# A change to a kernel

A Trainium2 kernel in Tile for eight cores. Each change is traced through the code before it is run; then its result is given, and at the end why.

## The inputs

From the reference program:

~~~python
D_MODEL = 1024
BATCH = 1
SEQ = 1024
DEPTH = 2
GRID_W = 64
CTX_LEN = 256
MIX_WIDTH = D_MODEL
N_MIXERS = 4
GROUP_WIDTH = MIX_WIDTH // N_MIXERS
HEAD_DIM = 64
RWKV_HEADS = GROUP_WIDTH // HEAD_DIM
DECAY_LORA = 64
ICLR_LORA = 64
GATE_LORA = 128
READ_COLS = GATE_LORA + GROUP_WIDTH
STATE_COLS = 2 * GROUP_WIDTH + 2 * DECAY_LORA + 2 * ICLR_LORA
RWKV_COLS = READ_COLS + STATE_COLS
POOL_WINDOWS = (2, 4, 8, 16)
POOL_GROUP_DIM = GROUP_WIDTH // len(POOL_WINDOWS)
FOURIER_GROUPS = 4
FOURIER_GROUP_DIM = GROUP_WIDTH // FOURIER_GROUPS
CONV_WIDTH = 31
N_IN = RWKV_COLS + GROUP_WIDTH + GROUP_WIDTH + 2 * GROUP_WIDTH
D_FF = -(-8 * D_MODEL // (3 * 256)) * 256
RMS_EPS = 1e-6
GN_EPS = 64e-5
LN_EPS = 1e-5
POS_BASE = 10000.0
kernel_name = 'hybrid_rwkv7_pool_fnet_conformer_dit'
~~~

The reference program's inputs, by name, type and shape, before any split over the cores:

~~~text
x: bfloat16 [1, 1024, 1024]
c: bfloat16 [1, 1024]
ctx: bfloat16 [1, 256, 1024]
c_ctx: bfloat16 [1024]
w_mod: bfloat16 [2, 1024, 6144]
b_mod: bfloat16 [2, 6144]
norm1_g: bfloat16 [2, 1024]
norm2_g: bfloat16 [2, 1024]
w_in: bfloat16 [2, 1024, 2176]
w_out: bfloat16 [2, 1024, 1024]
rwkv_mu_prev: bfloat16 [2, 1152]
rwkv_mu_next: bfloat16 [2, 1152]
rwkv_w0: bfloat16 [2, 2, 256]
rwkv_w2: bfloat16 [2, 2, 64, 256]
rwkv_a0: bfloat16 [2, 2, 256]
rwkv_a2: bfloat16 [2, 2, 64, 256]
rwkv_g2: bfloat16 [2, 128, 256]
rwkv_k_k: bfloat16 [2, 256]
rwkv_k_a: bfloat16 [2, 256]
rwkv_r_k: bfloat16 [2, 4, 64]
rwkv_gn_w: bfloat16 [2, 256]
rwkv_gn_b: bfloat16 [2, 256]
pool_w: bfloat16 [2, 4, 64, 64]
pool_scale: bfloat16 [2, 256]
fourier_w: bfloat16 [2, 256, 256]
conv_dw_w: bfloat16 [2, 31, 256]
conv_dw_b: bfloat16 [2, 256]
conv_ln_g: bfloat16 [2, 256]
conv_ln_b: bfloat16 [2, 256]
conv_pw: bfloat16 [2, 256, 256]
ffn_w_in: bfloat16 [2, 1024, 5632]
ffn_w_out: bfloat16 [2, 2816, 1024]
final_norm_g: bfloat16 [1024]
~~~

## The kernel

This version passes the check below. Parts that the changes do not touch are left out, as marked.

~~~python
import math
import numpy as np
import ml_dtypes
import concourse.bass as bass
import concourse.tile as tile
from concourse import mybir
BF = mybir.dt.bfloat16
F32 = mybir.dt.float32
I32 = mybir.dt.int32
A = mybir.AluOpType
AF = mybir.ActivationFunctionType
AX = mybir.AxisListType.X
PSUM = bass.MemoryType.PSUM
GROUP = [list(range(8))]
ALL = ("core_a", "core_b", "hbm")
HEAD = ("core_a", "core_b")
NPBF = ml_dtypes.bfloat16
CDEC = math.exp(-0.5) * 0.5
def input_shard_spec():
    return {
        "x": (None, ALL, None),
        "ctx": (None, ALL, None),
        "w_mod": (None, None, ALL),
        "rwkv_w2": (None, "hbm", None, HEAD),
        "rwkv_a2": (None, "hbm", None, HEAD),
        "rwkv_w0": (None, "hbm", HEAD),
        "rwkv_a0": (None, "hbm", HEAD),
        "rwkv_k_k": (None, HEAD),
        "rwkv_k_a": (None, HEAD),
        "rwkv_r_k": (None, HEAD, None),
    }
class Pack:
    def __init__(self, lead):
        self.lead, self.cols, self.n = lead, {}, 0
        self.parts = []
    def add(self, name, arr):
        arr = np.asarray(arr, dtype=np.float64)
        self.cols[name] = (self.n, arr.shape[-1])
        self.n += arr.shape[-1]
        self.parts.append(arr)
    def array(self, dt):
        return np.ascontiguousarray(np.concatenate(self.parts, axis=-1).astype(dt))
def make_consts():
    i = np.arange(128)
    eye = np.eye(128)
    cm = Pack(())
    cm.add("ident", eye)
    cm.add("o1024", np.full((128, 1), 1 / 1024))
    cm.add("o256", np.full((128, 1), 1 / 256))
    cm.add("bo64", np.stack([(i < 64) / 64, (i >= 64) / 64], 1))
    cm.first = cm.n
    cm.add("one", np.ones((128, 1)))
    cm.add("bd16", (i[:, None] // 16 == i[None] // 16))
    same64 = (i[:, None] // 64 == i[None] // 64)
    ang = 2 * np.pi * ((i[:, None] % 64) * (i[None] % 64) % 64) / 64
    cm.add("cd", np.where(same64, np.cos(ang), 0) / 8)
    cm.add("sd", np.where(same64, np.sin(ang), 0) / 8)
    cen = np.eye(64) - 1 / 64
    for hh in range(2):
        m = np.zeros((128, 128))
        m[0:64, 64 * hh:64 * hh + 64] = cen
        cm.add("cy%d" % hh, m)
    for hh in range(2):
        m = np.zeros((128, 128))
        m[64:128, 64 * hh:64 * hh + 64] = np.eye(64)
        cm.add("cb%d" % hh, m)
    for a, b in ((2, 2), (1, 2), (0, 1), (0, 2)):
        cm.add("d%d%d" % (a, b), np.diag(np.where(i < 64, a, b)))
    cm.add("lnc", eye - 1 / 256)
    cm.add("lno", -np.ones((128, 128)) / 256)
    cm.add("fold", np.eye(16)[i % 16])
    dp = Pack((2,))
    before = np.stack([i[:, None] < i[None], i[:, None] > i[None]])
    eq = np.stack([eye, eye]).astype(bool)
    after = before.transpose(0, 2, 1)
    blk = lambda n: (i[:, None] // n == i[None] // n)[None]
    dp.add("excl", before)
    dp.add("incl", before | eq)
    dp.add("rest", after)
    dp.add("m_rb", before | eq)
    dp.add("m_ak", before)
    dp.add("m_rk", before | eq)
    dp.add("pt", before & blk(16))
    dp.add("o32", before & blk(32) & ~blk(16))
    dp.add("o64", before & blk(64) & ~blk(32))
    dp.add("o128", before & ~blk(64))
    dp.add("p", after & blk(16))
    cp = Pack((8,))
    t = np.arange(1024)
    full = 2 * np.pi * (np.outer(t, t) % 1024) / 1024
    tc_ = np.arange(256)
    fullc = 2 * np.pi * (np.outer(tc_, tc_) % 256) / 256
    sl = lambda f, n: np.stack([f[:, n * s:n * s + n].reshape(8, n, n).transpose(1, 0, 2).reshape(n, 8 * n) for s in range(8)])
    cp.add("ctx", sl(np.cos(full) / 32, 128))
    cp.add("stx", sl(-np.sin(full) / 32, 128))
    slc = lambda f: np.stack([f[:, 32 * s:32 * s + 32].reshape(2, 128, 32).transpose(1, 0, 2).reshape(128, 64) for s in range(8)])
    cp.add("ctc", slc(np.cos(fullc) / 16))
    cp.add("stc", slc(-np.sin(fullc) / 16))
    fp = Pack((8,))
    omega = 1.0 / (10000.0 ** (np.arange(256, dtype=np.float32) / np.float32(256)))
    enc = lambda p: np.concatenate([np.sin(p[:, None] * omega), np.cos(p[:, None] * omega)], 1)
    er = enc(np.arange(16).astype(np.float32))
    fp.add("posr", np.stack([er[2 * s:2 * s + 2].T.reshape(4, 128, 2).transpose(1, 0, 2).reshape(128, 8) for s in range(8)]))
    inv = np.zeros((8, 128, 2, 192))
    for s in range(8):
        for j in range(2):
            for hf in range(2):
                hw = (1, 2, 4, 8)[2 * j + hf]
                for base, T, n, o in ((128 * s, 1024, 128, 0), (32 * s, 256, 32, 160)):
                    tt = base + np.arange(n)
                    c = (np.clip(tt + hw, 0, T) - np.clip(tt - hw, 0, T)) + (np.clip(tt + hw + 1, 0, T) - np.clip(tt - hw + 1, 0, T))
                    inv[s, 64 * hf:64 * hf + 64, j, o:o + n] = 1.0 / c
    ec = enc(np.arange(64).astype(np.float32))
    fp.add("posc", np.broadcast_to(ec.T.reshape(4, 128, 64).transpose(1, 0, 2).reshape(128, 256), (8, 128, 256)))
    fc = Pack((8,))
    fc.add("invc", inv.reshape(8, 128, 384))
    return cm, dp, cp, fp, fc
class Bank:
    def __init__(self, nc, t):
        self.nc, self.t, self.seen = nc, t, set()
    def mm(self, out, lhsT, rhs, key=0):
        first = key not in self.seen
        self.seen.add(key)
        if first:
            self.last = self.nc.tensor.matmul(out, lhsT, rhs, start=True, stop=True)
        else:
            self.last = self.nc.tensor.matmul(out, lhsT, rhs, start=False, stop=True, skip_group_check=True)
        return self.last
class Weights:
    def __init__(self, nc, pool, bufs):
        self.nc, self.pool, self.bufs = nc, pool, bufs
        self.units, self.tiles, self.issued, self.used = [], [], 0, 0
    def add(self, shape, loads):
        self.units.append((shape, loads))
    def issue(self, upto):
        while self.issued < min(upto, len(self.units)):
            shape, loads = self.units[self.issued]
            flat = self.pool.tile([128, 4096], BF, tag="w", bufs=self.bufs, name="w%d" % self.issued)
            n = int(np.prod(shape))
            v = flat[:, 0:n].rearrange("p (k n) -> p k n", k=shape[0])
            for dst, src in loads:
                self.nc.sync.dma_start(out=dst(v), in_=src)
            self.tiles.append(v)
            self.issued += 1
    def fill(self, hold=0, limit=10 ** 9):
        self.issue(min(self.used + self.bufs - hold, limit))
    def next(self):
        self.used += 1
        assert self.used <= self.issued
        return self.tiles[self.used - 1]
DBG = None
class Done(Exception):
    pass
def kernel(tc, ins, outs):
    nc = tc.nc
    with tc.tile_pool(name="sb", bufs=1) as sb, tc.tile_pool(name="ps", bufs=1, space=PSUM) as pp:
        try:
            body(tc, nc, ins, outs, sb, pp)
        except Done:
            pass
def body(tc, nc, ins, outs, sb, pp):
    V, S, T, P = nc.vector, nc.scalar, nc.tensor, nc.gpsimd
    cm, dp, cp, fp, fc = make_consts()
    def dbg(name, ap):
        if DBG != name:
            return
        n = ap.free_size() if hasattr(ap, "free_size") else int(np.prod(ap.shape[1:]))
        p = ap.shape[0]
        tmp = sb.tile([128, 4096], BF, tag="w", bufs=8, name="dbg")[:, 0:n]
        V.memset(tmp[:], 0.0)
        o = tmp[0:p, :]
        if len(ap.shape) == 3:
            o = o.rearrange("p (a b) -> p a b", a=ap.shape[1])
        if len(ap.shape) == 4:
            o = o.rearrange("p (a b c) -> p a b c", a=ap.shape[1], b=ap.shape[2])
        V.tensor_copy(o, ap)
        nc.sync.dma_start(out=outs[0][:, 0:n], in_=tmp[:])
        raise Done()
    def tl(shape, dt=BF, tag=None, bufs=1):
        return sb.tile(shape, dt, tag=tag, name=tag, bufs=bufs)
    cur = ["ps"]
    def bank(tag=None, dt=F32):
        tag = tag or cur[0]
        t = pp.tile([128, 512 if dt == F32 else 1024], dt, tag=tag, name=tag, bufs={"acc": 2, "mx": 2, "ps": 4}[tag])
        return Bank(nc, t)
    pid = nc.partition_id()
    dd = pid % 2
    hh = pid // 2
    warm = tl([128, 512], tag="rtmp")
    V.memset(warm[:], 0.0)
    wb = bank("mx")
    for _ in range(20):
        wb.mm(wb.t[:], warm[:, 0:128], warm[:])
    cmt = tl([128, cm.n], tag="cm")
    cmd = nc.inline_tensor(cm.array(NPBF), name="c_cm")
    nc.sync.dma_start(out=cmt[:, 0:cm.first], in_=cmd[:, 0:cm.first])
    ccr = tl([16, 128], tag="ccr")
    nc.sync.dma_start(out=ccr[0:8, :], in_=ins["c"][0].rearrange("(a b) -> a b", a=8))
    nc.sync.dma_start(out=ccr[8:16, :], in_=ins["c_ctx"].rearrange("(a b) -> a b", a=8))
    ws = Weights(nc, sb, 8)
    full = lambda v: v
    kp = lambda a: a.rearrange("(k p) n -> p k n", p=128)
    def add_mod(l):
        for u in range(2):
            ws.add((8, 384), [(full, kp(ins["w_mod"][l, :, 384 * u:384 * u + 384]))])
    def add_win(l):
        for o, n in ((128, 512), (640, 512), (0, 128), (1152, 512), (1664, 512)):
            ws.add((8, n), [(full, kp(ins["w_in"][l, :, o:o + n]))])
    def add_rest(l):
        for u in range(2):
            ws.add((8, 512), [(full, kp(ins["w_out"][l, :, 512 * u:512 * u + 512]))])
        for u in range(11):
            ws.add((8, 512), [
                ((lambda v: v[:, :, 0:256]), kp(ins["ffn_w_in"][l, :, 256 * u:256 * u + 256])),
                ((lambda v: v[:, :, 256:512]), kp(ins["ffn_w_in"][l, :, 2816 + 256 * u:2816 + 256 * u + 256]))])
        for u in range(6):
            n = min(4, 22 - 4 * u)
            ws.add((n, 1024), [(full, kp(ins["ffn_w_out"][l, 512 * u:512 * u + 128 * n, :]))])
    add_mod(0)
    add_win(0)
# ... lines 221 to 223 left out
    LIM = len(ws.units)
    add_rest(1)
    ws.issue(1)
    xin = tl([128, 1024], tag="ta")
    nc.sync.dma_start(out=xin[:], in_=ins["x"][0])
    cin = tl([32, 1024], tag="tta")
    nc.sync.dma_start(out=cin[:], in_=ins["ctx"][0])
    fpt = tl([128, fp.n], F32, tag="fp")
    nc.sync.dma_start(out=fpt[:], in_=nc.inline_tensor(fp.array(np.float32), name="c_fp")[bass.ds(pid, 1)].rearrange("o p n -> (o p) n"))
    ws.issue(2)
    vrow = tl([64, 2, 128], tag="hc")
    vrow2 = tl([22, 2, 128], tag="csq")
# ... lines 236 to 240 left out
    for name, n in (("b_mod", 48), ("norm1_g", 8), ("norm2_g", 8), ("rwkv_gn_w", 2), ("rwkv_gn_b", 2), ("pool_scale", 2),
                    ("conv_dw_b", 2), ("conv_ln_g", 2), ("conv_ln_b", 2)):
        vt = vrow[r:r + n, :, :] if r < 64 else vrow2[r - 64:r - 64 + n, :, :]
        vecs.append((vt, ins[name].rearrange("l (a b) -> a l b", a=n)))
        r += n
    vecs.append((vrow2[12:20, 0, :], ins["final_norm_g"].rearrange("(a b) -> a b", a=8)))
    for o, i in vecs[0:3]:
        nc.sync.dma_start(out=o, in_=i)
    smalls = []
    for w, name in enumerate(("rwkv_mu_prev", "rwkv_mu_next")):
# ... lines 251 to 255 left out
    def small_loads(n):
        for o, i in smalls[:n]:
            nc.sync.dma_start(out=o, in_=i)
        del smalls[:n]
    small_loads(6)
# ... lines 261 to 263 left out
    def late_loads(part):
        ds_ = lambda name, pack, dt, i: nc.inline_tensor(pack.array(dt), name=name)[bass.ds(i, 1)].rearrange("o p n -> (o p) n")
        if part == 0:
            nc.sync.dma_start(out=cmt[:, cm.first:], in_=cmd[:, cm.first:])
        elif part == 1:
            nc.sync.dma_start(out=dpt[:], in_=ds_("c_dp", dp, NPBF, dd))
        else:
            nc.sync.dma_start(out=fct[:], in_=ds_("c_fc", fc, np.float32, pid))
            nc.sync.dma_start(out=cpt[:], in_=ds_("c_cp", cp, NPBF, pid))
    scr = tl([1, 4], tag="scr")
    def fence(ap):
        return tc.issue_after(nc.sync.dma_start(out=scr[0:1, 0:2], in_=ap).ins)
    def pick(pack, t):
        def get(name):
            o, n = pack.cols[name]
            return t[:, o:o + n]
        return get
    CM, DP, CP, FP, FC = pick(cm, cmt), pick(dp, dpt), pick(cp, cpt), pick(fp, fpt), pick(fc, fct)
    ident = CM("ident")
    ccz = bank(dt=BF)
    T.transpose(ccz.t[:, 0:16], ccr[:], ident[0:16, 0:16])
    cth = tl([128, 16], F32, tag="cth")
# ... lines 286 to 290 left out
    h = tl([128, 8, 160], F32, tag="h")
    xp = bank(dt=BF)
    xpv = xp.t[:].rearrange("p (k t) -> p k t", k=8)
    for k in range(8):
        T.transpose(xpv[:, k, :], xin[:, 128 * k:128 * k + 128], ident)
    cpz = bank(dt=BF)
    cpv = cpz.t[:, 0:256].rearrange("p (k t) -> p k t", k=8)
    for k in range(8):
# ... lines 299 to 310 left out
    muq = muv[:, 0:72].rearrange("p (l n) -> p l n", l=4)
    vb = bank(dt=BF)
    for l in range(2):
        T.transpose(vb.t[:, 64 * l:64 * l + 64], vrow[:, l, :], ident[0:64, 0:64])
    V.tensor_copy(vec[:, :, 0:64], vb.t[:, 0:128].rearrange("p (l n) -> p l n", l=2))
    def vec_late():
        vb = bank("acc", dt=BF)
        for l in range(2):
            T.transpose(vb.t[:, 128 * l:128 * l + 22], vrow2[:, l, :], ident[0:22, 0:22])
        V.tensor_copy(vec[:, :, 64:86], vb.t[:, 0:256].rearrange("p (l n) -> p l n", l=2)[:, :, 0:22])
    modp, mdt = [], []
    mod_done = []
    def modulation(l, mw):
        mb = bank()
        for u in range(2):
            w = mw[u]
            for j in range(3):
# ... lines 328 to 330 left out
                yield
        ms = tl([128, 12], F32, tag="ms", bufs=2)
        V.tensor_copy(ms[:], mb.t[:, 0:12])
        if l == 0:
            with fence(ms[0:1, 0:1].bitcast(BF)):
                ws.issue(4)
                prep_dma(0)
                ws.issue(6)
                late_loads(0)
                small_loads(20)
        md = tl([128, 8, 12], F32, tag="md%d" % l)
        with tc.collective(replica_groups=GROUP, shared_outs=[md[:]], sems=1) as cc:
            (r1,) = cc.sems
            inc = cc.remote_dma_broadcast_einops(md[:], ms[:], remote_sem=r1, repeat="R p f -> S p R f")
            cc.wait_inc(r1, inc, acquire=[md[:]])
        mdt.append(md)
        mp = tl([128, 48, 2], F32, tag="mp%d" % l)
# ... lines 348 to 358 left out
    def shift_coefs():
        vb = bank("acc", dt=BF)
        T.transpose(vb.t[:, 0:74], murow[:], ident[0:74, 0:74])
        for l in range(2):
# ... lines 363 to 365 left out
        def musel(dst, lo, idx):
            src = muq[lo:lo + 64, :, bass.ds(idx, 1)] if not isinstance(idx, int) else muq[lo:lo + 64, :, idx:idx + 1]
            for l in range(2):
                V.tensor_copy(m3[lo:lo + 64, l, dst, 0:3:2].unsqueeze(2), src[:, l:4:2, :])
# ... lines 370 to 382 left out
    def newton(m, n, tag):
        y = tl([128, n], F32, tag=tag + "y", bufs=2)
        t = tl([128, n], F32, tag=tag + "t", bufs=2)
        V.tensor_scalar(t[:].bitcast(I32), m.bitcast(I32), 1, -1, A.logical_shift_right, A.bitwise_xor)
        mg = magic[:, 0:1].broadcast_to([128, n])
        V.tensor_tensor(y[:].bitcast(I32), t[:].bitcast(I32), mg, A.add)
        for _ in range(2):
            V.tensor_tensor(t[:], y[:], y[:], A.mult)
            V.scalar_tensor_tensor(t[:], t[:], -0.5, m, A.mult, A.mult)
            V.scalar_tensor_tensor(y[:], t[:], 1.5, y[:], A.add, A.mult)
        return y
    EPS = (1e-6, 64e-5)
# ... lines 395 to 397 left out
    def sqrt_next(ins):
        with tc.issue_after(ins):
            S.activation(epst[:, 2:3], epst[:, 0:1], AF.Sqrt)
    def busy(b, n, ins):
        if b is not None:
            with tc.issue_after(ins.ins):
                for _ in range(n):
                    T.matmul(b.t[:, 0:128], ident, ident, start=True, stop=True)
    def rstd(sqs, col, n, eps, tag="rs", idle=None):
        b = bank()
        for i, s in enumerate(sqs):
# ... lines 409 to 411 left out
            if i % 2:
                busy(idle, 3 if i < len(sqs) - 1 else 8, last_mm)
        tot = max(col(i)[2] for i in range(len(sqs))) + n
        m = tl([128, tot], F32, tag=tag + "m", bufs=2)
        if eps in EPS:
            S.activation(m[:], b.t[:, 0:tot], AF.Sqrt, bias=epst[:, EPS.index(eps):EPS.index(eps) + 1])
            y = tl([128, tot], F32, tag=tag + "y", bufs=2)
            V.reciprocal(y[:], m[:])
            return y
# ... lines 421 to 423 left out
    def spread(b, y, cols, ctx=True, stride=0):
        n = y.shape[1]
        hl = tl([128, 2, 8], tag="hl", bufs=2)
        V.tensor_copy(hl[:, 0, 0:n], y[:])
        hl_ins[0] = V.tensor_tensor(hl[:, 1, 0:n], y[:], hl[:, 0, 0:n], A.subtract).ins
        for cx, cc, o, half in cols:
            p, w = (slice(0, 128), 128) if not half else (slice(64 * half - 64, 64 * half), 64)
            for t in range(2):
                b.mm(b.t[p, o:o + 128], hl[:, t, cx:cx + 1].broadcast_to([128, w]), ident, key=half)
                if ctx:
                    b.mm(b.t[p, o + 128:o + 160], hl[:, t, cc:cc + 1].broadcast_to([128, w]), ident[:, 96:128], key=half)
        return b.last
    def norm(mod, l, which, nt, out):
# ... lines 437 to 444 left out
        for a in range(4):
            V.tensor_tensor(hn[:, 2 * a:2 * a + 2, 0:nt], h[:, 2 * a:2 * a + 2, 0:nt],
                            b.t[:, 0:nt].unsqueeze(1).broadcast_to([128, 2, nt]), A.mult)
            for k in (2 * a, 2 * a + 1):
                sh, sc = 8 * which + k, 8 * which + 8 + k
                if k % 2:
                    V.tensor_scalar(out[:, k, 0:128], hn[:, k, 0:128], mod[:, sc, 0:1], mod[:, sh, 0:1], A.mult, A.add)
                else:
                    S.activation(out[:, k, 0:128], hn[:, k, 0:128], AF.Identity, bias=mod[:, sh, 0:1], scale=mod[:, sc, 0:1])
                if nt > 128:
# ... lines 455 to 485 left out
    def prep_dma(l):
        q = nc.sync
        q.dma_start(out=bdl[0:64, 0:64], in_=ins["rwkv_w2"][l, 0])
        q.dma_start(out=bdl[64:65, 0:64], in_=ins["rwkv_w0"][l])
        q.dma_start(out=bdl[64:65, 64:128], in_=ins["rwkv_a0"][l])
        q.dma_start(out=a2r[64:128, :], in_=ins["rwkv_a2"][l, 0])
        q.dma_start(out=bc[:, 0, :], in_=ins["rwkv_k_a"][l:l + 1, :].broadcast_to([128, 64]))
        q.dma_start(out=bc[:, 1, :], in_=ins["rwkv_r_k"][l].broadcast_to([128, 64]))
        q.dma_start(out=wf[:], in_=kp(ins["fourier_w"][l]))
    def prep_dma2(l):
        q = nc.sync
        for g in range(2):
            o = 64 * g
            q.dma_start(out=bdp[o:o + 64, :, o:o + 64], in_=ins["pool_w"][l, g:4:2].rearrange("g c d -> c g d"))
        q.dma_start(out=pw[:], in_=kp(ins["conv_pw"][l]))
        q.dma_start(out=g2[:], in_=ins["rwkv_g2"][l])
    def prep_dve(l):
# ... lines 503 to 505 left out
        def diag(out, p, n, coef):
            w = n.stop - n.start
            V.tensor_tensor(out, ident[p, n].unsqueeze(1).broadcast_to([p.stop - p.start, 3, w]),
                            coef.unsqueeze(2).broadcast_to([p.stop - p.start, 3, w]), A.mult)
        m3k = tl([128, 3], F32, tag="m3k", bufs=2)
        V.tensor_scalar(m3k[hi, :], m3[hi, l, 0, :], muv[hi, 72 + l:73 + l], None, A.mult)
        diag(d0[lo, :, 0:64], lo, lo, m3[lo, l, 0, :])
# ... lines 513 to 520 left out
    def prep_cw(l, j):
        if True:
            ct = sb.tile([128, 4096], BF, tag="w", bufs=ws.bufs, name="cw")[:, 0:3968].rearrange("p (t c) -> p t c", t=31)
            cf = cvec[:, l, :].rearrange("p (t j) -> p t j", j=2)[:, :, j]
            for t0 in range(0, 31, 8):
                n = min(8, 31 - t0)
                P.tensor_tensor(ct[:, t0:t0 + n], ident.unsqueeze(1).broadcast_to([128, n, 128]),
                                cf[:, t0:t0 + n].unsqueeze(2).broadcast_to([128, n, 128]), A.mult)
        return ct
    def prep_four():
        for k in range(2):
            b = bank()
            b.mm(b.t[:, 0:256], CM("cd"), wf[:, k, :])
            b.mm(b.t[:, 256:512], CM("sd"), wf[:, k, :])
            S.activation(gfo[:, k, :], b.t[:], AF.Copy)
    sqrt_next(cth_i)
    for _ in modulation(0, [ws.next(), ws.next()]):
        pass
    mod0_last = mod_done[0]
    acc_rng = ((0, 3), (3, 6), (6, 8))
    SEG = ((1, 0, 2), (259, 2, 6), (259 + 512, 6, 10))
    tilecol = lambda i: 1 + 128 * i if i < 2 else 259 + 128 * (i - 2)
    for l in range(2):
        last = l == 1
        nt = 128 if last else 160
        mod = modp[l]
        hm = tl([128, 8, 160], tag="hm")
# ... lines 548 to 559 left out
        sbuf = tl([128, 8, 3, 160], tag="xt")
        sv = sbuf[:].rearrange("p (h d) b t -> p h d b t", d=2)
        P.memset(sbuf[64:128, :, 2, :], 0.0)
        w = ws.next()
        wv = w.rearrange("p k (two h c) -> p k h two c", two=2, h=4)
        for j in range(2):
# ... lines 566 to 571 left out
            V.tensor_copy(sv[:, 2 * j:2 * j + 2, 1, 0, :], sv[:, 2 * j:2 * j + 2, 0, 0, :])
        w = ws.next()
        wv = w[:, :, 256:512].rearrange("p k (two d c) -> p k d two c", two=2, d=2)
        b = bank()
# ... lines 576 to 582 left out
        for j in range(2):
# ... lines 584 to 588 left out
            V.tensor_copy(sv[0:64, 2 * j:2 * j + 2, 1, 2, :], sv[0:64, 2 * j:2 * j + 2, 0, 2, :])
        with tc.collective(replica_groups=GROUP, shared_outs=[seq[:]], sems=1) as cc:
            (r1,) = cc.sems
            i1 = cc.remote_dma_broadcast_einops(seq[:, :, 259:1283].rearrange("p b (r t) -> p b r t", r=8), sbuf[:, :, :, 0:128],
                                                remote_sem=r1, rearrange="R p S b t -> S p b R t")
            i2 = cc.remote_dma_broadcast_einops(seq[:, :, 1:257].rearrange("p b (r t) -> p b r t", r=8), sbuf[:, :, :, 128:160],
                                                remote_sem=r1, rearrange="R p S b t -> S p b R t")
            cw.append(prep_cw(l, 1))
            cc.wait_inc(r1, i1 + i2, acquire=[seq[:]])
        if l == 0:
            with fence(seq[0:1, 0, 259:261]):
                late_loads(1)
                ws.issue(7)
                late_loads(2)
                prep_dma2(0)
        def uput(j, psum):
            S.activation(uh[:, j, 16:144], psum[:, 0:128], AF.Copy)
            if not last:
                V.tensor_copy(uh[:, j, 176:208], psum[:, 128:160])
        cur[0] = "mx"
        w = ws.next()
        b = bank()
        for k in range(8):
            b.mm(b.t[:, 0:nt], w[:, k, :], hm[:, k, 0:nt])
        uput(0, b.t)
        w = ws.next()
        uf = tl([128, 2, 160], tag="uf")
        for m in range(4):
# ... lines 617 to 619 left out
            if m < 2:
                uput(1 + m, b.t)
            else:
                S.activation(uf[:, m - 2, 0:nt], b.t[:, 0:nt], AF.Copy)
        cur[0] = "ps"
        def columns2():
            if l == 0:
                prep_four()
            w = ws.next()
            for j in range(2):
                ba, bb = bank("acc"), bank("acc")
# ... lines 631 to 652 left out
            pqa = sb.tile([128, 4096], BF, tag="w", bufs=ws.bufs, name="pqa")[:].rearrange("p (r f) -> p r f", r=8)
            with tc.collective(replica_groups=GROUP, shared_outs=[edo[:], pqa], sems=1) as cc:
                (r1,) = cc.sems
                i1 = cc.remote_dma_broadcast_einops(edo[:, 1:9, 0:64 * (5 if last else 6)], ed[:, 0:5 if last else 6, :].rearrange("p j t -> p (j t)"),
                                                    remote_sem=r1, repeat="R p f -> S p R f")
                i1 = i1 + cc.remote_dma_broadcast_einops(pqa, pq[:], remote_sem=r1, repeat="R p f -> S p R f")
                cc.wait_inc(r1, i1, acquire=[edo[:], pqa])
            lf = edo[:, bass.ds(pid, 1), 0:320].rearrange("p o (j s e t) -> p (o j) s e t", j=5, s=2, e=2)
            rt = edo[:, bass.ds(pid + 2, 1), 0:320].rearrange("p o (j s e t) -> p (o j) s e t", j=5, s=2, e=2)
            for s, (o, n) in enumerate(((0, 128), (160, 32))):
                P.tensor_copy(uh[:, :, o:o + 16], lf[:, :, s, 1, :])
# ... lines 664 to 666 left out
        if last:
            pqa, pool_after = columns2()
        nx = 128 if last else 192
        segs = ((0, 0, 128),) if last else ((0, 0, 128), (160, 128, 32))
        bview = lambda b: b.t[:, 0:320].rearrange("p (j t) -> p j t", j=2)[:, :, 0:nt]
        for c, i0, i1 in SEG:
# ... lines 673 to 678 left out
        for i in range(0, 10, 2):
# ... lines 680 to 687 left out
            if i in (2, 6):
                S.activation(rkv[:, i:i + 2].rearrange("p s a c -> p (s a c)"), b.t[:], AF.Copy)
            else:
                V.tensor_copy(rkv[:, i:i + 2].rearrange("p s a c -> p (s a c)"), b.t[:])
        rr, kraw, kk, vv = (rkv[:, :, a, :] for a in range(4))
# ... lines 693 to 758 left out
        with fence(pqa[0:1, 0, 0:2]):
            ws.fill(hold=3)
        ycat = tl([128, 8, 160], tag="ycat")
        with tc.issue_after(pool_after):
# ... lines 763 to 771 left out
        def acc_of(m):
            a = next(a for a, (x, z) in enumerate(acc_rng) if x <= m < z)
            return accs[a], accs[a].t[:, 160 * (m - acc_rng[a][0]):160 * (m - acc_rng[a][0]) + nt]
        def wout(ks, m):
            a, o = acc_of(m)
            for k in ks:
                a.mm(o, wo[m // 4][:, k, 128 * (m % 4):128 * (m % 4) + 128], ycat[:, k, 0:nt])
            return a.last
        def mixers():
# ... lines 781 to 827 left out
            for j in range(2):
                for k in range(2):
                    b.mm(b.t[:, 160 * j:160 * j + nt], CM("lnc") if j == k else CM("lno"), hc[:, k, 0:nt])
            csq = tl([128, 2, 160], tag="csq")
            if last:
# ... lines 833 to 884 left out
            dbg("ycat%d" % l, ycat[:, 2:8, 0:nt])
            ws.fill()
        mw = [ws.next(), ws.next()] if l == 0 else None
        def late():
            wo.extend([ws.next(), ws.next()])
            accs.extend([bank("acc"), bank("acc"), bank("mx")])
            for m in range(8):
                wout(range(2, 8), m)
                yield
        filler = mixers()
        def step(n=1):
            for _ in range(n):
                cur[0] = "mx"
                next(filler, None)
                cur[0] = "ps"
        ft = tl([128, 5, 4, 128], tag="seq")
        for p0 in range(0, 5, 2):
            n = min(2, 5 - p0)
            b = bank(dt=BF)
            for p in range(n):
                for a in range(4):
                    T.transpose(b.t[:, 512 * p + 128 * a:512 * p + 128 * a + 128],
                                tm[:, a, 2 * (p0 + p):2 * (p0 + p) + 2, :].rearrange("p i c -> p (i c)"), ident)
            (S.activation if p0 != 2 else V.tensor_copy)(ft[:, p0:p0 + n].rearrange("p a k t -> p (a k t)"), b.t[:, 0:512 * n],
                                                        *((AF.Copy,) if p0 != 2 else ()))
        rx = tl([128, 10, 4, 128], tag="rm")
        rm = rx[:, :, 1:4, :]
# ... lines 912 to 941 left out
        GR = ((0, 4), (4, 8), (8, 10))
        tags = ["ps", "ps", "acc"]
        cnt = [0]
        def item(tag, mms, add=None):
            o = tl([128, 10, 128], tag=tag)
            for gi, (i0, i1) in enumerate(GR):
                b = bank(tags[cnt[0] % len(tags)])
                cnt[0] += 1
                for i in range(i0, i1):
                    for lt, rh in mms(i) + ([(ident, add[:, i])] if add is not None and gi != 1 else []):
                        b.mm(b.t[:, 128 * (i - i0):128 * (i - i0) + 128], lt, rh)
                src = b.t[:, 0:128 * (i1 - i0)].rearrange("p (i t) -> p i t", t=128)
                if gi != 1:
                    S.activation(o[:, i0:i1], src, AF.Copy)
                elif add is None:
                    V.tensor_copy(o[:, i0:i1], src)
                else:
                    V.tensor_tensor(o[:, i0:i1], src, add[:, i0:i1], A.add)
            return o
        def small(rhs, add, lhs):
            o = tl([128, 10, 16], tag="tc", bufs=2)
            b = bank(tags[cnt[0] % len(tags)])
            cnt[0] += 1
            for i in range(10):
                b.mm(b.t[:, 16 * i:16 * i + 16], lhs(i), rhs(i))
            V.tensor_tensor(o[:], b.t[:, 0:160].rearrange("p (i c) -> p i c", c=16), add, A.add)
            return o
# ... lines 969 to 990 left out
        for i0, i1 in GR:
            n = i1 - i0
            tml = V.tensor_tensor(Tm[:, i0:i1].rearrange("p i (b c) -> p i b c", c=16), tcm[:, i0:i1].unsqueeze(2).broadcast_to([128, n, 8, 16]),
                            CM("bd16").rearrange("p (b c) -> p b c", c=16).unsqueeze(1).broadcast_to([128, n, 8, 16]), A.mult)
            tm_last = tml
        Tt = item("tta", lambda i: [(Tm[:, i], ident)])
        step()
        for lev in range(2):
            w1 = item("pb", lambda i: [(xt[:, i, 1 + lev], Tm[:, i])])
            step()
            g = "ba"[lev % 2]
            T2 = item("t" + g, lambda i: [(Tt[:, i], w1[:, i])], add=Tm) if lev == 0 else None
            step()
            Tt = item("tt" + g, lambda i: [(w1[:, i], Tt[:, i])], add=Tt)
            step()
            Tm = T2
        dbg("tt%d" % l, Tt[:])
        step(100)
        tags = ["ps"]
        filler = late()
        av = tl([128, 10, 64], tag="av")
        for i0, i1 in ((0, 8), (8, 10)):
            b = bank()
            for i in range(i0, i1):
                b.mm(b.t[:, 64 * (i - i0):64 * (i - i0) + 64], rm[:, i, 1, :], vv[:, i, :])
            S.activation(av[:, i0:i1], b.t[:, 0:64 * (i1 - i0)].rearrange("p (i c) -> p i c", c=64), AF.Copy)
        z1 = tl([128, 10, 128], tag="qb")
        for i0, i1 in GR:
            b = bank()
            for i in range(i0, i1):
                o = 128 * (i - i0)
                b.mm(b.t[:, o:o + 64], Tt[:, i], tm[:, 0, i, :])
                b.mm(b.t[:, o + 64:o + 128], Tt[:, i], av[:, i, :])
            zs = b.t[:, 0:128 * (i1 - i0)].rearrange("p (i t) -> p i t", t=128)
            if i0 == 4:
                V.tensor_copy(z1[:, i0:i1], zs)
            else:
                S.activation(z1[:, i0:i1], zs, AF.Copy)
        y1 = item("pb", lambda i: [(xt[:, i, 3], z1[:, i])])
        zz = item("qa", lambda i: [(Tt[:, i], y1[:, i])], add=z1)
        dbg("zz%d" % l, zz[:])
        with tc.issue_after(tm_last.ins):
            V.tensor_reduce(coef[:], pr[:], AX, A.add)
            V.tensor_tensor(bon[:], vv, coef[:].unsqueeze(2).broadcast_to([128, 10, 64]), A.mult)
        for i0, i1 in ((0, 8), (8, 10)):
            b = bank()
            for i in range(i0, i1):
                b.mm(b.t[0:64, 64 * (i - i0):64 * (i - i0) + 64], zz[:, i, 0:64], be[:, i, :])
            V.tensor_tensor(mt[0:64, i0:i1, :], b.t[0:64, 0:64 * (i1 - i0)].rearrange("p (i c) -> p i c", c=64), dpc[:, i0:i1, :], A.add)
            b = bank()
            for i in range(i0, i1):
                o = b.t[0:64, 64 * (i - i0):64 * (i - i0) + 64]
                b.mm(o, be[:, i, :], zz[:, i, 64:128])
                b.mm(o, ke[:, i, :], vv[:, i, :])
            S.activation(bs[0:64, i0:i1], b.t[0:64, 0:64 * (i1 - i0)].rearrange("p (i c) -> p i c", c=64), AF.Copy)
        mtf, bsf, ssf = (a[:].rearrange("p i c -> p (i c)") for a in (mt, bs, sst))
        def slot(i):
            j = 1 - i if i < 2 else 11 - i
            return i + dd * (j - i)
        b1, b2 = bank(), bank()
        reg = lambda i: (b1 if i < 5 else b2, (b1 if i < 5 else b2).t[0:64, 64 * (i % 5):64 * (i % 5) + 64])
        for i in range(9):
            bb, o = reg(i)
            bb.mm(o, ident[:, 0:64], bsf[:, bass.ds(slot(i) * 64, 64)])
            if i:
                bb.mm(o, mtf[:, bass.ds(slot(i) * 64, 64)], sst[:, i, :])
            V.tensor_copy(sst[0:64, i + 1, :], o)
            if i > 2:
                step()
        dbg("sst%d" % l, sst[:])
        y0 = 2 if last else 0
        for i0, i1 in GR:
            b = bank()
            for i in range(max(i0, y0), i1):
                o = b.t[0:64, 128 * (i - i0):128 * (i - i0) + 128]
                b.mm(o, zz[:, i, 0:64], rm[:, i, 0, :])
                s = i % 2
                b.mm(o, ident[:, 64 * s:64 * s + 64], ft[:, i // 2, 1, :])
            ii = max(i0, y0)
            S.activation(rpt[0:64, ii:i1], b.t[0:64, 128 * (ii - i0):128 * (i1 - i0)].rearrange("p (i t) -> p i t", t=128), AF.Copy)
        ysb = tl([128, 1280], tag="pa")
        for i0, i1 in GR:
            b = bank()
            ii = max(i0, y0)
            for i in range(ii, i1):
                c = slice(128 * (i - i0), 128 * (i - i0) + 128)
                o = b.t[0:64, c]
                b.mm(o, vv[:, i, :], rm[:, i, 2, :], key=0)
                b.mm(o, zz[:, i, 64:128], rm[:, i, 0, :], key=0)
                b.mm(o, ssf[:, bass.ds(slot(i) * 64, 64)], rpt[:, i, :], key=0)
                b.mm(b.t[64:128, c], bon[:, i, :], ident, key=1)
            if i0 == 4:
                ysb_i = S.activation(ysb[:, 128 * ii:128 * i1], b.t[:, 128 * (ii - i0):128 * (i1 - i0)], AF.Copy).ins
            else:
                V.tensor_copy(ysb[:, 128 * ii:128 * i1], b.t[:, 128 * (ii - i0):128 * (i1 - i0)])
        dbg("ysb%d" % l, ysb[:])
        ret = tl([128, 8, 160], tag="pb")
        with tc.collective(replica_groups=GROUP, shared_outs=[ret[:]], sems=1) as cc:
            (r1,) = cc.sems
            i1 = cc.remote_dma_broadcast_einops(ret[:, :, 0:128], ysb[:, 256:1280].rearrange("p (s t) -> p s t", s=8),
                                                remote_sem=r1, rearrange="R p S t -> S p R t")
            if not last:
                i1 = i1 + cc.remote_dma_broadcast_einops(ret[:, :, 128:160], ysb[:, 0:256].rearrange("p (s t) -> p s t", s=8),
                                                         remote_sem=r1, rearrange="R p S t -> S p R t")
            cc.wait_inc(r1, i1, acquire=[ret[:]])
        pool_after = nc.cur_bb.bb.instructions[-1]
        step(100)
        sqrt_next(ysb_i)
        idle = bank("mx")
        cb, bb = bank(), bank()
        for j in range(2):
            for hd in range(2):
                for d in range(2):
                    cb.mm(cb.t[:, 160 * j:160 * j + nt], CM("cy%d" % hd), ret[:, 4 * j + 2 * hd + d, 0:nt])
                    bb.mm(bb.t[:, 160 * j:160 * j + nt], CM("cb%d" % hd), ret[:, 4 * j + 2 * hd + d, 0:nt])
        gsq = tl([128, 2, 160], tag="csq")
        if last:
            V.memset(gsq[:, :, 128:160], 0.0)
        S.activation(gsq[:, :, 0:nt], bview(cb), AF.Square)
        y = rstd([gsq[:, j, :] for j in range(2)], lambda i: (CM("bo64"), 2 * i, 4 + 2 * i), 2, 64e-5, tag="rg", idle=idle)
        cen = tl([128, 2, 160], F32, tag="cen")
        bon2 = tl([128, 2, 160], F32, tag="bon2")
        for j in range(2):
            S.activation(bon2[:, j, 0:nt], bb.t[:, 160 * j:160 * j + nt], AF.Identity, bias=vec[:, l, 66 + j:67 + j])
            V.scalar_tensor_tensor(cen[:, j, 0:nt], cb.t[:, 160 * j:160 * j + nt], vec[:, l, 64 + j:65 + j], gate[:, j, 0:nt], A.mult, A.mult)
        rb = bank()
        busy(idle, 8, spread(rb, y, [(2 * j + z, 4 + 2 * j + z, 160 * j, z + 1) for j in range(2) for z in range(2)], ctx=not last))
        with tc.issue_after(hl_ins[0]):
            V.tensor_tensor(bon2[:, :, 0:nt], bon2[:, :, 0:nt], gate[:, :, 0:nt], A.mult)
        V.tensor_tensor(cen[:, :, 0:nt], cen[:, :, 0:nt], bview(rb), A.mult)
        V.tensor_tensor(ycat[:, 0:2, 0:nt], cen[:, :, 0:nt], bon2[:, :, 0:nt], A.add)
        dbg("yr%d" % l, ycat[:, 0:2, 0:nt])
        for m in range(8):
            wo_last = wout(range(2), m)
        ws.fill()
        def residual(g):
            for a, (x, z) in enumerate(acc_rng):
                for m in range(x, z):
                    _, o = acc_of(m)
                    V.scalar_tensor_tensor(h[:, m, 0:128], o[:, 0:128], mod[:, 8 * g + m, 0:1], h[:, m, 0:128], A.mult, A.add)
                if not last:
                    tmp = tl([128, 3, 32], F32, tag="rtmp", bufs=1)
                    src = accs[a].t[:, 0:160 * (z - x)].rearrange("p (m t) -> p m t", t=160)[:, :, 128:160]
                    V.tensor_tensor(tmp[:, 0:z - x, :], src, mod[:, 8 * g + x:8 * g + z, 1:2].broadcast_to([128, z - x, 32]), A.mult)
                    V.tensor_tensor(h[:, x:z, 128:160], h[:, x:z, 128:160], tmp[:, 0:z - x, :], A.add)
        residual(2)
        if not last:
            with tc.issue_after(wo_last.ins):
                for _ in modulation(1, mw):
                    pass
        dbg("hm_%d" % l, h[:])
        hm = tl([128, 8, 160], tag="hm")
        norm(mod, l, 3, nt, hm)
        act = tl([128, 22, 160], tag="rm")
        for u in range(11):
            w = ws.next()
            bg, bu = bank(), bank()
            for s in range(2):
                for k in range(8):
                    bg.mm(bg.t[:, 160 * s:160 * s + nt], w[:, k, 128 * s:128 * s + 128], hm[:, k, 0:nt])
            for s in range(2):
                for k in range(8):
                    bu.mm(bu.t[:, 160 * s:160 * s + nt], w[:, k, 256 + 128 * s:256 + 128 * s + 128], hm[:, k, 0:nt])
            tg = tl([128, 2, 160], tag="tg", bufs=2)
            tg_i = S.activation(tg[:, :, 0:nt], bview(bg), AF.Tanh, scale=0.5).ins
            sgu = tl([128, 2, 160], tag="sgu", bufs=2)
            V.scalar_tensor_tensor(sgu[:, :, 0:nt], tg[:, :, 0:nt], 1.0, bview(bg), A.add, A.mult)
            di = V.tensor_tensor(act[:, 2 * u:2 * u + 2, 0:nt], sgu[:, :, 0:nt], bview(bu), A.mult)
            if u == 4 and not last:
                with fence(act[0:1, 0, 0:2]):
                    prep_dma(l + 1)
                    prep_dma2(l + 1)
            if u == 8 and not last:
                with tc.issue_after(di.ins):
                    prep_dve(l + 1)
            ws.fill(limit=LIM if not last else 10 ** 9)
        sqrt_next(tg_i)
        if not last:
            prep_four()
        accs = [bank("acc"), bank("acc"), bank("mx")]
        for u in range(6):
            w = ws.next()
            for k in range(w.shape[1]):
                for m in range(8):
                    a, o = acc_of(m)
                    a.mm(o, w[:, k, 128 * m:128 * m + 128], act[:, 4 * u + k, 0:nt])
            ws.fill(limit=LIM if not last else 10 ** 9)
        residual(5)
        dbg("h_%d" % l, h[:])
    sq = tl([128, 8, 160], tag="qa")
    S.activation(sq[:], h[:], AF.Square)
    y = rstd([sq[:, k, :] for k in range(8)], lambda i: (CM("o1024"), 0, 1), 1, 1e-6)
    hg = tl([128, 8, 128], tag="ta")
    for k in range(8):
        V.tensor_scalar(hg[:, k, :], h[:, k, 0:128], vec[:, 0, 76 + k:77 + k], None, A.mult)
    b = bank(dt=BF)
    for k in range(8):
        T.transpose(b.t[:, 128 * k:128 * k + 128], hg[:, k, :], ident)
    fo = tl([128, 1024], tag="tta")
    V.tensor_scalar(fo[:], b.t[:], y[:, 0:1], None, A.mult)
    fa = [sb.tile([128, 4096], BF, tag="w", bufs=ws.bufs, name="fa%d" % i)[:].rearrange("p (r f) -> p r f", r=8) for i in range(2)]
    with tc.collective(replica_groups=GROUP, shared_outs=fa, sems=1) as cc:
        (r1,) = cc.sems
        inc = 0
        for i in range(2):
            inc = inc + cc.remote_dma_broadcast_einops(fa[i], fo[:, 512 * i:512 * i + 512], remote_sem=r1, repeat="R p f -> S p R f")
        cc.wait_inc(r1, inc, acquire=fa)
    for i in range(2):
        nc.sync.dma_start(out=outs[0][0, :, 512 * i:512 * i + 512].rearrange("(r p) f -> p r f", p=128), in_=fa[i])
~~~

## The check

Each version is built for the chip and then run in the instruction-level simulator with its race detector on. The run must end, and the outputs must be finite and agree with the reference within bounds. A version can fail by a data race, a semaphore race, a deadlock, NaN or inf, wrong values, a read of memory that it has not written, or a refusal by the build. The simulator fills memory that was never written with NaN and refuses most reads of bytes that still belong to an earlier tile. Tile gives a tile its slot at its first write; tiles of one tag take their slots in the order in which the code first writes them, while other ready work may be reordered; a deadlock over slots is found when the kernel is built. The race detector takes semaphore waits and drains, with what follows from them, as order. Queue order serves between TensorE's matmuls and transposes, except in the row-tile case below; on another engine it does not order a compute instruction's write after an earlier compute instruction's read, whatever the distance. It also counts as data races, when nothing orders them, two engines on one PSUM bank and 32-partition quadrant, reads included; two matmuls from different row tiles of one tiling mode into one bank and quadrant; and two Pool instructions in which different Q7 cores both read or both write the same 16 partitions, the cores being counted from each operand's start partition. A wait on an engine's compute instruction covers its earlier compute instructions. Most reads of SBUF or PSUM bytes last written under another tensor's name are refused, padding included.

## Change 1, to the kernel above

~~~diff
--- before.py
+++ after.py
@@ -4,6 +4,7 @@
 import concourse.bass as bass
 import concourse.tile as tile
 from concourse import mybir
+from concourse.replica_groups import get_cc_xor_peer_info
 BF = mybir.dt.bfloat16
 F32 = mybir.dt.float32
 I32 = mybir.dt.int32
@@ -1188,12 +1189,20 @@
         T.transpose(b.t[:, 128 * k:128 * k + 128], hg[:, k, :], ident)
     fo = tl([128, 1024], tag="tta")
     V.tensor_scalar(fo[:], b.t[:], y[:, 0:1], None, A.mult)
-    fa = [sb.tile([128, 4096], BF, tag="w", bufs=ws.bufs, name="fa%d" % i)[:].rearrange("p (r f) -> p r f", r=8) for i in range(2)]
+    fa = [sb.tile([128, 4096], BF, tag="w", bufs=ws.bufs, name="fa%d" % i)[:].rearrange("p (r f) -> p r f", r=4) for i in range(2)]
     with tc.collective(replica_groups=GROUP, shared_outs=fa, sems=1) as cc:
         (r1,) = cc.sems
-        inc = 0
-        for i in range(2):
-            inc = inc + cc.remote_dma_broadcast_einops(fa[i], fo[:, 512 * i:512 * i + 512], remote_sem=r1, repeat="R p f -> S p R f")
-        cc.wait_inc(r1, inc, acquire=fa)
-    for i in range(2):
-        nc.sync.dma_start(out=outs[0][0, :, 512 * i:512 * i + 512].rearrange("(r p) f -> p r f", p=128), in_=fa[i])
+        for arm in tc.SwitchCoreId([mybir.EngineType.Pool, mybir.EngineType.SP], n=128):
+            me = arm.logical % 8
+            first = arm.logical - me
+            if me:
+                to = get_cc_xor_peer_info(arm.logical, me, node_id_4=arm.node_id_4)
+                cc.remote_dma(fa[me // 4][:, me % 4, :], fo[:], remote_sem=r1, pid=to.peer_pid, routing_id=to.peer_routing_id,
+                              dma_engine_mask=to.peer_dma_mask)
+            else:
+                total = sum(bin(get_cc_xor_peer_info(first + r, r, node_id_4=arm.node_id_4).peer_dma_mask).count("1") for r in range(1, 8))
+                cc.wait_entry_barrier(synchronizes=[])
+                cc.wait_inc(r1, total, acquire=fa)
+                nc.sync.dma_start(out=outs[0][0, 0:128, :], in_=fo[:])
+                nc.sync.dma_start(out=outs[0][0, 128:512, :].rearrange("(r p) f -> p r f", p=128), in_=fa[0][:, 1:4])
+                nc.sync.dma_start(out=outs[0][0, 512:1024, :].rearrange("(r p) f -> p r f", p=128), in_=fa[1])
~~~

### Trace

1. The hunks in order.
- Import: adds `get_cc_xor_peer_info`, a helper evaluated at build time.
- `fa`: still two [128, 4096] BF tiles of tag "w". The view changes from r=8, f=512 to r=4, f=1024.
- Send: two broadcasts of 512 columns are replaced by one `cc.remote_dma` of the whole `fo` per nonzero core, under `tc.SwitchCoreId` over Pool and SP.
- Wait: the wait on `r1` now exists only where `me == 0`, with a summed `total` and an added `wait_entry_barrier`.
- Output: three DMAs on the core with `me == 0` replace two on every core.

2. Shapes. 4 × 1024 = 4096, so the new view covers the tile exactly, at 8192 bytes per partition as before. Tag "w" keeps `bufs=ws.bufs` = 8, so SBUF does not grow. `fo` is [128, 1024] BF and `fa[me // 4][:, me % 4, :]` is [128, 1024] BF. Source and destination match in shape and dtype, so there is no cast.

3. Slots in `fa`.
- me=1 writes `fa[0][:, 1]`, me=3 writes `fa[0][:, 3]`, me=4 writes `fa[1][:, 0]`, and me=7 writes `fa[1][:, 3]`. The seven destinations are distinct.
- `fa[0][:, 0]` has no writer. Is it read? The output takes `fa[0][:, 1:4]` and the whole of `fa[1]`, while core 0's own rows come from `fo[:]`. No unwritten byte of `fa` reaches the output.

4. Rows. `hg` transposed gives 128 tokens on partitions, 8 × 128 columns.
- Rows 0:128 come from `fo` of core 0.
- Rows 128:512 are 384 = 3 × 128, with r=0 matching slot 1, core 1.
- Rows 512:1024 are 4 × 128, with r=0 matching core 4.
- The old output used `(r p)` with r as the core number. The token order is the same and all 1024 columns are covered.

5. Peer choice. For arm.logical = 13, me = 5, first = 8 and 13 xor 5 = 8, the group's core 0. For 7, 7 xor 7 = 0. Because `first` is a multiple of 8, xor with `me` always clears the low three bits. With n=128 there are 16 whole groups of 8, and each core takes only its own arm.

6. Count. A sender r in group `first` calls the helper with (first + r, r) and passes `peer_dma_mask`. The receiver sums the bit counts of the mask for the same pair (first + r, r), r = 1..7, and the same `node_id_4`. The mask is therefore the same one on both sides.
- Is one increment per engine right? The Trainium skill's DMA page states that each participating engine's last descriptor is a strongly ordered +1 to the semaphore after that engine's data. One per set bit agrees with that for the engines used.
- Do 128 partitions use every engine in the mask? The printed lines do not show how `cc.remote_dma` splits the transfer. A mask of 2, 4, 8 or 16 engines divides 128. This equality rests on the API.

7. Several senders share `r1`. Could the wait be met early? The wait is for the whole `total`, and each of the seven transfers gives its share only once. The sum is reached only when every engine of every sender has posted. No later transfer in this collective adds to it, so the hazard of filling one wait with another's increments has no extra increments to draw on.

8. Is core 0's slot free when a sender writes? The "w" slots held `ffn_w_in` and `ffn_w_out` weights that core 0's matmuls read. `shared_outs=fa` still puts these tiles in the collective, whose entry barrier carries readiness, and senders issue inside that collective. Core 0 sends nothing remote, so nothing of its own would consume the barrier. `cc.wait_entry_barrier(synchronizes=[])` consumes it there explicitly. The empty list fits, because no remote write by core 0 has to be ordered after it. Core 0's readiness does not depend on receiving data, so no cycle appears.

9. Local order. `fo` is last written by `V.tensor_scalar(fo[:], ...)`. Its readers are the remote DMA and, on core 0, a sync DMA, both traced accesses of one tile and so ordered by Tile. The reads of `fa` stand after `cc.wait_inc(r1, total, acquire=fa)` in the same arm and name the acquired tiles. Pool and SP are both listed in the switch, which covers the waiting engine and the engine issuing `nc.sync.dma_start`. The two may be different engines. The `acquire` list is what hands the tiles to the SP reads, as in the old code where the output DMAs followed it.

10. Operand rules. All source and destination memories are SBUF or DRAM, no PSUM is involved, and the partition is dim 0 on each SBUF side. `fa[0][:, 1:4]` against "p r f" is [128, 3, 1024] on both sides. The output regions 0:128, 128:512 and 512:1024 do not overlap, so the three DMAs need no order between them.

11. What the senders lose. Cores 1 to 7 no longer write `outs[0]` and never wait on `r1`. Nobody increments their `r1`, so no increment is left over. Is their output compared? The printed code gives an input shard spec and no output spec. If each core's copy were checked, seven would be unwritten, which would show as NaN. The check text says only "the outputs". If the result is taken from the first core, the version is complete. The printed lines do not settle this.

12. Weighing. Addressing, counts, slot coverage and token order all agree. The riskiest new access is the seven remote writes into core 0's `fa` followed by its SP reads. It is closed by `cc.wait_inc(r1, total, acquire=fa)` with masks computed from the same pairs. The remaining risks are the unwritten outputs of cores 1 to 7, first in rank, and then a builder refusal of DMAs inside the switch. The forecast is that the version passes, with moderate confidence.

Verdict before the run: it passes the check (chance of passing: 64 in 100).

### Result

The version passed the check.

## Why change 1 passed

A near version read memory that it had not written, or went out of bounds:

~~~text
concourse.bass_interp.WorkerFailure: Worker process crashed during simulation: 2 (exit code 1), 3 (exit code 1), 5 (exit code 1), 6 (exit code 1), 8 (exit code 1)
Worker 2 raised RuntimeError: Attempt to read data for sbuf tensor fa0_5097 (id: 348) accessed memory that's potentially conflicting with
- w44_4497 (line 139, id: 317)
(The other workers' errors are in this exception's `raised`, and on stderr.)
~~~

From that version to this one:

~~~diff
--- before.py
+++ after.py
@@ -1193,5 +1193,5 @@
     with tc.collective(replica_groups=GROUP, shared_outs=fa, sems=1) as cc:
         (r1,) = cc.sems
-        for arm in tc.SwitchCoreId([mybir.EngineType.Pool], n=128):
+        for arm in tc.SwitchCoreId([mybir.EngineType.Pool, mybir.EngineType.SP], n=128):
             me = arm.logical % 8
             first = arm.logical - me
@@ -1204,5 +1204,5 @@
                 cc.wait_entry_barrier(synchronizes=[])
                 cc.wait_inc(r1, total, acquire=fa)
-    nc.scalar.dma_start(out=outs[0][0, 0:128, :], in_=fo[:])
-    nc.sync.dma_start(out=outs[0][0, 128:512, :].rearrange("(r p) f -> p r f", p=128), in_=fa[0][:, 1:4])
-    nc.sync.dma_start(out=outs[0][0, 512:1024, :].rearrange("(r p) f -> p r f", p=128), in_=fa[1])
+                nc.sync.dma_start(out=outs[0][0, 0:128, :], in_=fo[:])
+                nc.sync.dma_start(out=outs[0][0, 128:512, :].rearrange("(r p) f -> p r f", p=128), in_=fa[0][:, 1:4])
+                nc.sync.dma_start(out=outs[0][0, 512:1024, :].rearrange("(r p) f -> p r f", p=128), in_=fa[1])
~~~

The change could most easily have broken at the reads of `fa`. Only the core with `me == 0` is sent anything. On the other seven, `fa` is a fresh tile over bytes of an earlier "w" tile. The line that keeps it right is `else:`, with the three `nc.sync.dma_start` lines inside it. Only the receiving core runs them.

`cc.wait_inc(r1, total, acquire=fa)` itself executes nothing. It declares the count, and that core's later reads of `fa` wait for it. The SP reads stand in the same arm, so they wait for that arm's `total`. This is why `mybir.EngineType.SP` is in the switch.

In the near version the output DMAs stood after the join, so every core ran them. Its message names workers 2, 3, 5, 6 and 8, and for worker 2 a read of `fa0` that meets bytes of `w44`. The only line that reads `fa[0]` is the DMA from `fa[0][:, 1:4]`, and seven of the eight cores run it with nothing sent into their `fa`. Waiting does not help there: a read after the join waits for the largest count over the arms, and the join pads the other arms up to it, so the count is met although no data came. The deciding rule is the check's: most reads of bytes that still belong to an earlier tile are refused.

The sources also agree: `fa[me // 4][:, me % 4, :]` fills slots 1 to 3 of `fa[0]` and all four of `fa[1]`, exactly the parts read.

On a chip. No chip run of this version is shown, and a pass in the simulator leaves that open.

The trace in hindsight. The forecast was right. Steps 3, 4 and 9 carry it: the written slots equal the read slots, the row order holds, and the reads share the arm with the wait. Step 3 covers core 0 only; that the reads are withheld from the other seven appears in step 1, as a listing of the output DMAs, and in step 11, as a loss of output, but never as what keeps the reads of `fa` legal.

Step 11 is false in "Nobody increments their `r1`" and in that cores 1 to 7 never wait on it: the join pads the arms that announced less up to `total`, and at the end of the kernel every announced count is waited for. Step 8 is unsupported in "consumes it there explicitly. The empty list fits, because no remote write by core 0 has to be ordered after it": no printed line shows that reason, so it was a guess. Step 6 rested on the interface for one increment per mask bit; the pass settles that count in the simulator. It also settles step 11's doubt: outputs left unwritten on seven cores did not fail the check.

To carry over. When an all-to-all send becomes a gather to one core, check that each read of the receive buffer stands in the receiving core's arm, after the declared count, and covers only slots that some sender writes.
